# A change to a kernel

A Trainium2 kernel in Tile. Each change is traced through the code before it is run; then its result is given, and at the end why.

## The inputs

From the reference program:

~~~python
D_MODEL = 1024
BATCH = 1
SEQ = 256
DEPTH = 1
CHUNK = 64
Q_BLOCK = 2 * CHUNK
HEAD_DIM = 64
N_FOX_HEADS = 8
N_SB_HEADS = 8
FOX_WIDTH = N_FOX_HEADS * HEAD_DIM
SB_WIDTH = N_SB_HEADS * HEAD_DIM
MIX_WIDTH = FOX_WIDTH + SB_WIDTH
IN_COLS = 3 * FOX_WIDTH + N_FOX_HEADS + 3 * SB_WIDTH
PEER_HEADS = 8
PEER_N_KEYS = 128
PEER_N_EXPERTS = PEER_N_KEYS * PEER_N_KEYS
PEER_TOPK = 16
PEER_D_KEY = 256
PEER_HALF = PEER_D_KEY // 2
PEER_TOKEN_BLOCK = 128
N_MOD = 6
EPS = 1e-6
DEPTH_2 = 2
N_EVEN = (DEPTH_2 + 1) // 2
N_ODD = DEPTH_2 // 2
DIFF_HEADS = 4
DIFF_QK_DIM = 64
DIFF_V_DIM = 2 * DIFF_QK_DIM
ATTN_Q_BLOCK = 128
MOBA_HEADS = 4
MOBA_HEAD_DIM = 128
MOBA_BLOCK = 256
MOBA_TOPK = 3
MOBA_Q_CHUNK = 64
DIFF_QK_W = DIFF_HEADS * 2 * DIFF_QK_DIM
DIFF_V_W = DIFF_HEADS * DIFF_V_DIM
MOBA_W = MOBA_HEADS * MOBA_HEAD_DIM
HY_IN_W = 2 * DIFF_QK_W + DIFF_V_W + 3 * MOBA_W
HY_MIX_W = DIFF_V_W + MOBA_W
GLA_HEADS = 4
GLA_K_W = D_MODEL // 2
GLA_V_W = D_MODEL
GLA_GATE_RANK = 16
def setup_inputs(seed=0):
    out = dict(first_inputs(seed))
    for name, value in second_inputs(seed + 1).items():
        if name != "x":
            out[name + "_2"] = value
    return out
def setup_inputs(seed=0):
    import zlib
    import numpy as np
    out = dict(_drawn_inputs(seed))
    spreads = {}
    factors = {'diff_lambda_2': 4.63, 'diff_subln_2': 8.0, 'gla_b_gate_2': 8.0, 'gla_norm_2': 8.0}
    for name, (base, spread) in spreads.items():
        noise = np.random.default_rng([zlib.crc32(name.encode()), seed]).standard_normal(out[name].shape)
        drawn = base * np.exp(spread * noise) if base else spread * noise
        out[name] = jnp.asarray(drawn.astype(out[name].dtype))
    for name, factor in factors.items():
        out[name] = (out[name] * factor).astype(out[name].dtype)
    return out
~~~

## The kernel

This version passes the check below. Parts that the changes do not touch are left out, as marked.

~~~python
import math
from contextlib import ExitStack
import concourse.bass as bass
from concourse import act_sets
from concourse import mybir
F32 = mybir.dt.float32
F32R = mybir.dt.float32r
BF16 = mybir.dt.bfloat16
U32 = mybir.dt.uint32
U8 = mybir.dt.uint8
AF = mybir.ActivationFunctionType
ALU = mybir.AluOpType
AX = mybir.AxisListType
P = 128
T = 256
D = 1024
KD = 8
NEG = -1e30
ALPHA = 4 ** 0.25
# ... lines 20 to 26 stand in the diff
HD = 64
LATE = [None, None] + ["wx"] * 4
NBIG = 10
EXP_LN = [s.name for s in act_sets.SETS].index("natural_log_exp_and_others")
_COLS = [("c", 8), ("b_ada", 48), ("g_mix", 8), ("g_ffn", 8), ("g_fox", 1), ("g_sb", 1), ("b_f", 1),
         ("b_gate", 4), ("gla_norm", 2), ("subln", 1), ("mg", 16), ("mb", 16), ("fg", 16), ("fb", 16), ("g_fin", 8)]
_CO = {}
# ... lines 34 to 38 left out
_CC = [("ident", 128), ("foxm", 128), ("sbm", 128), ("negu", 128), ("ones", 128), ("nones", 128),
# ... lines 40 to 43 left out
    _KO[_n] = (_o, _w)
    _o += _w
NCONST = _o
LEVELS = [64, 32, 16, 8, 4, 2, 1, 0]
class Kern:
# ... lines 49 to 55 stand in the diff
        self.n += 1
        return f"{s}_{self.n}"
    def t(self, pool, shape, dt=F32, tag=None, bufs=None):
        return pool.tile(shape, dt, name=self.nm(tag), tag=tag, **({} if bufs is None else {"bufs": bufs}))
    def pa(self):
# ... lines 61 to 68 left out
    def col(self, name, j=0, w=1):
        o, _ = _CO[name]
        return self.cols[:, o + j:o + j + w]
    def cst(self, name):
        o, w = _KO[name]
        return self.const[:, o:o + w]
    def load(self, src):
        raw = self.t(self.pw, [P, 1024], F32, "raw", bufs=4)
        self.loaded = self.nc.sync.dma_start(raw, src)
        return raw
# ... lines 79 to 88 stand in the diff
        else:
# ... lines 90 to 110 stand in the diff
               for k in range(KD)]
        self.last = ins[-1]
        return ins
    def rows(self, acc, W, XT, tb, first, last, halves=(0, 1)):
        mm = self.nc.tensor.matmul
        xh = XT[0][:, tb * P:(tb + 1) * P]
        xl = XT[1][:, tb * P:(tb + 1) * P]
        ops = [(xh, W[0]), (xh, W[1]), (xl, W[0])]
        ins = []
        for i, (x, w) in enumerate(ops):
            for hf in halves:
                ins.append(mm(acc[hf], x, w[:, hf * 512:(hf + 1) * 512], start=first and i == 0, stop=last and i == 2))
        return ins
    def rows_exact(self, acc, W, x, first, last):
        for hf in range(2):
            self.nc.tensor.matmul(acc[hf], x, W[:, hf * 512:(hf + 1) * 512], start=first, stop=last)
    def modulate(self, X, blocks, a, b, back):
        nc = self.nc
        for g in range(0, KD, 4):
            tp = self.pg()
            for j in range(4):
                nc.tensor.transpose(tp[:, j * P:(j + 1) * P], blocks[g + j], self.cst("ident"))
            for j in range(4):
                k, src = g + j, tp[:, j * P:(j + 1) * P]
                if j % 2:
                    nc.vector.tensor_scalar(X[:, k, :], src, a[:, k:k + 1], b[:, k:k + 1], op0=ALU.mult, op1=ALU.add)
                else:
                    nc.scalar.activation(X[:, k, :], src, AF.Identity, scale=a[:, k:k + 1], bias=b[:, k:k + 1])
        for g in range(0, KD, 4):
            tp = self.pg()
            for j in range(4):
                nc.tensor.transpose(tp[:, j * P:(j + 1) * P], X[:, g + j, :], self.cst("ident"))
            nc.scalar.copy(back[:, g * P:(g + 4) * P], tp)
    def accumulate(self, num, stag, W, X, done, early=0, pin=6, prev=lambda n, tb: ()):
        acc = [[self.pacc() for _ in range(2)] for _ in range(2)]
        held, begun = [], []
        for n in range(num):
            x = X(n)
            l = n - (num - stag)
            w = W(n, l if l >= 0 else None)
# ... lines 151 to 154 left out
            self.after(front[0], prev(n, 0))
            begun += front
            if early and n == early - 1:
                self.after(begun[6], self.turned)
            if early - 1 <= n < num - stag:
                for n, w, x in held:
                    self.after(self.rows(acc[1], w, x, 1, n == 0, n == num - 1)[0], prev(n, 1))
                held = []
        self.turned, self.front = [], front[-1]
        if done:
            done(0, acc[0])
        for hf in range(2):
            for j, (n, w, x) in enumerate(held):
                mm = self.rows(acc[1], w, x, 1, n == 0, n == num - 1, (hf,))[0]
                self.after(mm, prev(n, 1))
                if hf and j == pin:
                    self.after(mm, self.turned)
# ... lines 172 to 190 stand in the diff
            for tb in range(2):
                ts = slice(tb * P, (tb + 1) * P)
                for b, W in held:
                    for k in range(2):
                        xh, xl = X[0][:, 2 * b + k, ts], X[1][:, 2 * b + k, ts]
                        begun.append(mm(acc[tb], xh, W[0][:, k, :], start=b + k == 0, stop=False))
                        begun.append(mm(acc[tb], xh, W[1][:, k, :], start=False, stop=False))
                        begun.append(mm(acc[tb], xl, W[0][:, k, :], start=False, stop=b == 3 and k == 1))
            held = []
        self.after(begun[8], self.turned)
        for tb in range(2):
            put(tb, acc[tb])
    def rsqrt(self, v, n, r=None):
# ... lines 204 to 211 left out
        if r is not None:
# ... lines 213 to 215 left out
        nc.vector.scalar_tensor_tensor(out, t, 1.5, z, op0=ALU.add, op1=ALU.mult)
        return out
    def xtiles(self):
        return (self.t(self.px, [P, KD, T], F32R, "xh"), self.t(self.px, [P, KD, T], F32R, "xl"))
    def transpose_split(self, X, blocks, tb, ks, a, b=None):
        nc = self.nc
        hi, lo = X
        ts = slice(tb * P, (tb + 1) * P)
        for g in range(0, len(ks), 4):
            tp = self.pg()
            for j in range(g, min(g + 4, len(ks))):
                self.turned.append(nc.tensor.transpose(tp[:, (j - g) * P:(j - g + 1) * P], blocks[j], self.cst("ident")))
            n = min(4, len(ks) - g)
            f = self.t(self.ps, [P, 4, P], F32, "xf", bufs=2)
            for j in range(n):
                k = ks[g + j]
                src = tp[:, j * P:(j + 1) * P]
# ... lines 233 to 242 left out
            kk = slice(ks[g], ks[g] + st * (n - 1) + 1, st)
# ... lines 244 to 249 left out
    def cut(self, x):
        return [x[:, k * P:(k + 1) * P] for k in range(KD)]
    def exp_ln_tables(self, prev):
        nc = self.nc
        load = nc.scalar.add_instruction(mybir.InstLoadActFuncSet(
            name=nc.get_next_instruction_name(), ins=[], outs=[], act_func_set_id=EXP_LN))
        self.after(load, prev)
    def after(self, ins, prev):
        for p in prev:
            self.tc.add_manual_dep(ins.ins, p.ins.name, mybir.DependencyInfo(
                mybir.DependencyClass.NoSync, mybir.DependencyReason.DATA), reason="order")
    def rms_rows(self, x, eps, out):
# ... lines 262 to 266 left out
        nc.vector.tensor_scalar(v, ss, 1.0 / D, eps, op0=ALU.mult, op1=ALU.add)
        r = self.rsqrt(v, 1)
        nc.vector.tensor_scalar(out, x, r, None, op0=ALU.mult)
    def bcast_row(self, src):
        b = self.t(self.pq, [P, D], F32, "bc", bufs=2)
        self.nc.sync.dma_start(b, src.to_broadcast([P, D]))
        return b
    def run(self, upto=99):
        nc, tc = self.nc, self.tc
        PS = bass.MemoryType.PSUM
        with ExitStack() as es:
# ... lines 278 to 284 left out
            self.psg = pool("psg", 2, space=PS)
            self.psc = pool("psc", 4, space=PS)
            self.pd = pool("pd", 1, space=bass.MemoryType.DRAM)
            self.setup()
# ... lines 289 to 295 stand in the diff
                for n, phase in enumerate((self.hybrid, lambda: self.ffn(0), self.gla, lambda: self.ffn(1))):
                    if upto < 3 + n:
                        return
                    with tc.tile_pool(name=f"p{n}", bufs=1) as self.pe:
                        phase()
    def setup(self):
        nc, A = self.nc, self.A
# ... lines 303 to 307 left out
        for tb in range(2):
# ... lines 309 to 314 left out
    def mod_steps(self, j, acc):
        nc = self.nc
        for k, w in enumerate(self.pairs(self.A["w_ada"][j // 5])):
            if k == 0:
                nc.vector.tensor_scalar(acc, w, self.cs[:, k:k + 1], None, op0=ALU.mult)
            else:
                nc.vector.scalar_tensor_tensor(acc, w, self.cs[:, k:k + 1], acc, op0=ALU.mult, op1=ALU.add)
# ... lines 322 to 325 left out
    def mod_affine(self, g, a, b):
        nc = self.nc
        for n, o in ((0, b), (1, a)):
            m = self.t(self.ps, [P, 8], F32, "m8")
            for k, w in enumerate(self.pairs(self.A["w_ada_t"][1, :, n])):
                self.mod_dot(w, m[:, k:k + 1])
                if k < KD - 1:
# ... lines 333 to 340 left out
    def mod_bcast_steps(self, j, out, acc):
        nc = self.nc
        nc.sync.dma_start(out, self.A["b_ada"][0:1, j * 1024:(j + 1) * 1024].to_broadcast([P, D]))
        for k, _ in enumerate(self.mod_steps(j, acc)):
            if k == KD - 1:
                for hf in range(2):
                    ps = self.pg()
                    nc.tensor.matmul(ps, self.cst("ones"), acc[:, hf * 512:(hf + 1) * 512], start=True, stop=True)
                    nc.vector.tensor_tensor(out[:, hf * 512:(hf + 1) * 512], ps, out[:, hf * 512:(hf + 1) * 512], ALU.add)
            yield
    def first_block(self, es):
        nc, tc, A = self.nc, self.tc, self.A
        mixing = self.tc.tile_pool(name="pe", bufs=1, side="right")
        self.pe = self.ph = mixing.__enter__()
        self.nh = 2
        self.cs = self.t(self.pc, [P, 8], F32, "cs")
        self.cb = self.t(self.po, [P, D], F32, "xt", bufs=2)
        silu = nc.scalar.activation(self.cs, self.col("c", 0, 8), AF.Silu)
        self.exp_ln_tables([silu])
        for hf in range(2):
            ps = self.pacc()
            for r in range(4):
                nc.tensor.matmul(ps[:, r * P:(r + 1) * P], self.cs[:, 4 * hf + r:4 * hf + r + 1].to_broadcast([P, P]),
                                 self.cst("ident"), start=True, stop=True)
            nc.vector.tensor_copy(self.cb[:, hf * 512:(hf + 1) * 512], ps)
        xn = []
        for tb in range(2):
            o = self.t(self.pe, [P, D], F32, "gt") if tb else self.t(self.po, [P, D], F32, "xn")
            self.rms_rows(self.x[tb], 1e-6, o)
            xn.append(o)
        nc.vector.tensor_copy(self.identb, self.cst("ident"))
        nc.vector.tensor_copy(self.foxmb, self.cst("foxm"))
        nc.vector.tensor_copy(self.sbmb, self.cst("sbm"))
        xT = self.t(self.pe, [P, KD, T], F32, "V")
        for tb in range(2):
            for g in range(0, KD, 4):
                tp = self.pacc()
                for j in range(4):
                    nc.tensor.transpose(tp[:, j * P:(j + 1) * P], xn[tb][:, (g + j) * P:(g + j + 1) * P], self.cst("ident"))
                (nc.vector.tensor_copy if g else nc.scalar.copy)(xT[:, g:g + 4, tb * P:(tb + 1) * P],
                                                                 tp.rearrange("p (k t) -> p k t", k=4))
        X = self.xtiles()
        vacc = [[self.pacc() for _ in range(2)] for _ in range(2)]
        quad = [self.pa(), self.pa()]
        sc1 = self.t(self.pe, [P, 8], F32, "sc1")
        nc.vector.tensor_scalar(sc1, self.col("b_ada", 8, 8), 1.0, None, op0=ALU.add)
# ... lines 387 to 394 stand in the diff
            nc.vector.tensor_tensor(ab[:, 0:1], mp[:, 0:1], self.col("b_ada", k), ALU.add)
            nc.vector.scalar_tensor_tensor(ab[:, 1:2], mp[:, 1:2], sc1[:, k:k + 1], self.col("g_mix", k),
                                           op0=ALU.add, op1=ALU.mult)
            f = self.t(self.po, [P, T], F32, "w1", bufs=NW1)
# ... lines 399 to 402 left out
            if k % 2 == 0:
                qw = [w.rearrange("p (k q n) -> p k q n", k=2, q=4) for w in self.wblock(A["w_in_q"][k // 2])]
            for q in range(4):
# ... lines 406 to 408 left out
                kw = dict(skip_group_check=True)
                mm(out, L[0], xk[0], start=k == 0 and q % 2 == 0, stop=False, **kw)
                mm(out, L[0], xk[1], start=False, stop=False, **kw)
                mm(out, L[1], xk[0], start=False, stop=k == KD - 1, **kw)
            W = self.load(A["w_in_v"][k])
            for tb in range(2):
                self.rows_exact(vacc[tb], W, f[:, tb * P:(tb + 1) * P], k == 0, k == KD - 1)
        def ft(i):
            ps = self.pa()
            self.feat(ps[:, :T], A["w_in_f"][i], X)
            return ps[:, :T]
        def qtile(ps):
            qs = [self.t(self.pe, [P, 2, P], F32, f"q{tb}", bufs=(8 if tb else 3)) for tb in range(2)]
            for tb in range(2):
                for j in range(2):
                    nc.scalar.mul(qs[tb][:, j, :], ps[:, tb * P:(tb + 1) * P], self.cst("qm")[:, j:j + 1])
            return qs
        def ktile(ps):
            k = self.t(self.pe, [P, T], F32, "kt", bufs=8)
            nc.scalar.copy(k, ps)
            return k
        z = self.t(self.pe, [16, T], F32, "fz")
        nc.vector.tensor_scalar(z, quad[0][0:16, :T], self.col("b_f")[0:16], None, op0=ALU.add)
# ... lines 432 to 445 left out
        V = self.t(self.pe, [P, 2, D], F32, "V")
        for tb in range(2):
            for hf in range(2):
                (nc.vector.tensor_copy if hf else nc.scalar.copy)(V[:, tb, hf * 512:(hf + 1) * 512], vacc[tb][hf])
        V = [V[:, 0], V[:, 1]]
        a2, b2 = (self.t(self.pc, [P, 8], F32, n) for n in ("a2", "b2"))
        gt1 = self.t(self.pe, [P, D], F32, "gt")
        def mods():
            yield from self.mod_affine("g_ffn", a2, b2)
            yield from self.mod_bcast_steps(2, gt1, self.t(self.po, [P, D], F32, "xn"))
        def unit(i, tb, Y, pool, tpool):
# ... lines 457 to 463 left out
            self.mix_norm(i, o[:, :256], S, Y)
            yield
        order = [0, 4, 1, 5, 2, 6, 3, 7]
        def out_proj(tb, Y):
            acc = [self.pacc() for _ in range(2)]
            ws = self.pairs(A["w_out"]) if tb == 0 else (self.load(A["w_out"][n]) for n in range(KD))
            for n, (k, W) in enumerate(zip(order, ws)):
                self.rows_exact(acc, W, Y[:, k, :], n == 0, n == KD - 1)
            x = self.x[tb]
            y = self.t(self.po, [P, D], F32, "xn")
            for hf in range(2):
                sl = slice(hf * 512, (hf + 1) * 512)
                nc.vector.tensor_tensor(y[:, sl], acc[hf], gt1[:, sl], ALU.mult)
                nc.vector.tensor_tensor(x[:, sl], y[:, sl], x[:, sl], ALU.add)
            o = self.t(self.po, [P, D], F32, "xn")
            self.rms_rows(x, 1e-6, o)
            if tb == 0:
                self.X2 = self.t(self.px, [P, 2, KD, P], F32, "xh")
# ... lines 482 to 497 stand in the diff
        X2 = [out_proj(0, Y0), None]
        self.xt = xt
        qt = {}
        def query(tb, g):
# ... lines 502 to 520 stand in the diff
            for i in range(4):
                yield from unit(i, 1, Y1, self.pa, self.pacc)
            X2[1] = out_proj(1, Y1)
            mixing.__exit__(None, None, None)
            self.ph = es.enter_context(tc.tile_pool(name="ph", bufs=1, side="right", reuse_waits="tile"))
# ... lines 526 to 531 left out
        def done(tb, acc):
            x = self.x[tb]
            y = self.t(self.po, [P, D], F32, "xn")
            for hf in range(2):
                sl = slice(hf * 512, (hf + 1) * 512)
                nc.vector.tensor_tensor(y[:, sl], acc[hf], gt2[:, sl], ALU.mult)
                nc.vector.tensor_tensor(y[:, sl], y[:, sl], x[:, sl], ALU.add)
            self.rms_rows(y, 1e-6, x)
            self.transpose_split(self.X3, self.cut(x), tb, range(KD), lambda k: self.col("g_fin", k))
# ... lines 541 to 543 left out
        rest, routed, acc, self.slot = second(), {}, {}, 0
        self.pex = None
        self.turned = []
        query(0, 0)
        for n in range(2):
            for _ in route(n):
                pass
        gt2 = self.t(self.po, [P, D], F32, "gt2")
        gate = self.mod_bcast_steps(5, gt2, self.t(self.po, [P, D], F32, "ex", bufs=NEX))
        for _ in range(KD - 1):
            next(gate)
        for g in range(1, 4):
            query(0, g)
        next(gate)
        for n in range(16):
            tb, h = divmod(n, 8)
            if h == 0:
                acc[tb] = [self.pacc() for _ in range(2)]
            nxt = route(n + 2) if n < 14 else iter(())
            for step, _ in enumerate(self.experts(tb, *routed.pop(n), acc[tb], h == 0, h == 7)):
                if step % PACE[0] == PACE[1]:
                    next(rest, None)
                next(nxt, None)
            for _ in nxt:
                pass
            if h == 7:
                if tb == 0:
                    self.turned = []
                    self.X3 = self.xtiles()
# ... lines 573 to 578 stand in the diff
        per = lambda t: t.rearrange("p (h d) -> p h d", h=4)
        m = self.t(self.pe, [P, 256], F32, "mix", bufs=2)
        nc.scalar.activation(m, o, AF.Square)
        ss = self.t(self.ps, [P, 8], F32, "hss")[:, :4]
        nc.vector.tensor_reduce(ss, per(m), AX.X, ALU.add)
        v = self.t(self.ps, [P, 8], F32, "hv")[:, :4]
        nc.vector.scalar_tensor_tensor(v, S, 1e-6, S, op0=ALU.mult, op1=ALU.mult)
        nc.vector.scalar_tensor_tensor(v, ss, 1.0 / HD, v, op0=ALU.mult, op1=ALU.add)
        f = self.rsqrt(v, 4)
        nc.vector.tensor_tensor(per(m), per(o), f.unsqueeze(2).to_broadcast([P, 4, HD]), ALU.mult)
        tp = self.pg()
        for kind in range(2):
            nc.tensor.transpose(tp[:, kind * P:(kind + 1) * P], m[:, kind * P:(kind + 1) * P], self.cst("ident"))
        for kind, gain in enumerate((self.col("g_fox"), self.col("g_sb"))):
            k, src = i + 4 * kind, tp[:, kind * P:(kind + 1) * P]
            nc.scalar.mul(Y[:, k, :], src, gain)
    def pair_av(self, o, c, p, V, c0, tb, first):
        for kb in range(tb + 1):
            ins = self.nc.tensor.matmul(o[:, c:c + HD], p[:, kb * P:(kb + 1) * P], V[kb][:, c0:c0 + HD], start=not first,
                                        stop=kb == tb, skip_group_check=True)
            self.after(ins, first)
            first = first or [ins]
        return first
    def fox_pair(self, i, tb, q, k, V, F2, o, S, pool, tpool, first):
        nc = self.nc
        mm = nc.tensor.matmul
        kw = dict(skip_group_check=True)
        Fq, Fk = F2
        w, ts = (tb + 1) * P, slice(tb * P, (tb + 1) * P)
        L = pool()
        for j in range(2):
            h, c = 2 * i + j, j * w
            F = self.t(self.pe, [16, T], F32, "Fh", bufs=2)
            nc.scalar.mul(F[:, :w], Fk[:, :w], self.cst("e8")[0:16, h:h + 1])
            mm(L[:, c:c + w], q[:, j, :], k[:, :w], start=j == 0, stop=False, **kw)
            mm(L[:, c:c + w], Fq[:, ts], F[:, :w], start=False, stop=False, **kw)
            mm(L[:, c + tb * P:c + w], self.identb, self.foxmb, start=False, stop=True, **kw)
# ... lines 616 to 621 left out
        tp = tpool()
        for n in range(2 * (tb + 1)):
            nc.tensor.transpose(tp[:, n * P:(n + 1) * P], p[:, n * P:(n + 1) * P], self.cst("ident"))
# ... lines 625 to 628 left out
    def sb_pair(self, i, tb, q, k, V, F2, o, S, pool, tpool, first):
        nc = self.nc
        mm = nc.tensor.matmul
        kw = dict(skip_group_check=True)
# ... lines 633 to 654 left out
    def head_norm(self, o, eps, out, r=None):
        nc = self.nc
        _, a, h, dh = o.shape
        nh = a * h
# ... lines 659 to 683 left out
    def probs_t(self, p, pool=None):
        nc = self.nc
        tp = (pool or self.pg)()
        for i in range(3):
            nc.tensor.transpose(tp[:, i * P:(i + 1) * P], p[:, i * P:(i + 1) * P], self.cst("ident"))
# ... lines 689 to 691 left out
    def av(self, o, pt, V, c0, w, c, step, first):
        mm = self.nc.tensor.matmul
        kw = dict(skip_group_check=True)
# ... lines 695 to 707 left out
    def top16(self, src, vals, idx):
        nc = self.nc
        w = self.t(self.po, [P, 256], F32, "w1", bufs=NW1)[:, :src.shape[1]]
        nc.vector.max(vals[:, 0:8], src)
        nc.vector.max_index(idx[:, 0:8], vals[:, 0:8], src)
        nc.vector.match_replace(w, vals[:, 0:8], src, NEG)
        nc.vector.max(vals[:, 8:16], w)
        nc.vector.max_index(idx[:, 8:16], vals[:, 8:16], w)
    def route(self, h, q, routed, n):
        nc = self.nc
        keys = self.t(self.po, [P, 256], F32, "keys", bufs=2)
        nc.sync.dma_start(keys, self.A["keys"][:, h * 256:(h + 1) * 256])
        ps = self.pg()
        for p in range(2):
            self.scores = nc.tensor.matmul(ps[:, p * P:(p + 1) * P], q[p], keys[:, p * P:(p + 1) * P], start=True, stop=True)
        sc = self.t(self.po, [P, 256], F32, "w1", bufs=NW1)
        nc.scalar.copy(sc, ps[:, 0:256])
        hv = self.t(self.po, [P, 2, 16], F32, "hv2", bufs=2)
        hx = self.t(self.po, [P, 2, 16], U32, "hx", bufs=2)
# ... lines 727 to 730 left out
        cand = self.t(self.po, [P, 16, 16], F32, "w1", bufs=NW1)
        nc.vector.tensor_tensor(cand, hv[:, 0, :].unsqueeze(2).to_broadcast([P, 16, 16]),
                                hv[:, 1, :].unsqueeze(1).to_broadcast([P, 16, 16]), ALU.add)
        tv = self.t(self.po, [P, 16], F32, "tv", bufs=2)
        tp = self.t(self.po, [P, 16], U32, "tp", bufs=2)
        self.top16(cand.rearrange("p a b -> p (a b)"), tv, tp)
        yield
        pos = self.t(self.po, [P, 2, 16], U32, "pos", bufs=2)
        nc.vector.tensor_scalar(pos[:, 0, :], tp, 4, None, op0=ALU.logical_shift_right)
        nc.vector.tensor_scalar(pos[:, 1, :], tp, 15, None, op0=ALU.bitwise_and)
        io = self.cst("iota16")
        I = self.t(self.po, [P, 2, 16], F32, "I", bufs=2)
        for p in range(2):
            m = self.t(self.po, [P, 16, 16], F32, "w1", bufs=NW1)
            nc.vector.tensor_tensor(m, io.unsqueeze(1).to_broadcast([P, 16, 16]),
                                    pos[:, p, :].unsqueeze(2).to_broadcast([P, 16, 16]), ALU.is_equal)
# ... lines 747 to 755 stand in the diff
        nc.scalar.activation(gate, tv, AF.Exp, bias=nm, accum_out=s)
        nc.vector.reciprocal(s, s)
        nc.vector.tensor_scalar(gate, gate, s, None, op0=ALU.mult)
        routed[n] = ids, gate
    def experts(self, tb, ids, gate, acc, first, last):
        nc = self.nc
        for j0 in range(0, 16, GQ):
            yield
            d = self.t(self.po, [P, GQ], F32, "d", bufs=4)
            rows = []
            for j in range(GQ):
                self.slot += 1
                own = self.pex is None or self.slot % (NEX + NEX2) < NEX
                r = self.t(self.po if own else self.pex, [P, 2 * D], F32, "ex", bufs=NEX if own else NEX2)
                nc.gpsimd.indirect_dma_start(out=r, out_offset=None, in_=self.A["ex"],
                                             in_offset=bass.IndirectOffsetOnAxis(ap=ids[:, j0 + j:j0 + j + 1], axis=0))
# ... lines 772 to 775 left out
            a = self.t(self.po, [P, GQ], F32, "ga", bufs=4)
            nc.scalar.activation(a, d, AF.Gelu)
            nc.vector.tensor_tensor(a, a, gate[:, j0:j0 + GQ], ALU.mult)
            for j in range(GQ):
                dg = self.t(self.po, [P, P], F32, "dg", bufs=NDG)
                self.dg = nc.scalar.mul(dg, self.cst("ident"), a[:, j:j + 1])
                for hf in range(2):
                    nc.tensor.matmul(acc[hf], dg, rows[j][:, D + hf * 512:D + (hf + 1) * 512],
                                     start=first and j0 + j == 0, stop=last and j0 + j == 15)
    def residual_norm(self, n, l, final=False):
# ... lines 786 to 789 left out
        X = None if final else self.xtiles()
        gc, bc = ("mg", "mb") if n == 0 else ("fg", "fb")
        def done(tb, acc):
# ... lines 793 to 795 left out
            for hf in range(2):
                sl = slice(hf * 512, (hf + 1) * 512)
                nc.vector.scalar_tensor_tensor(y[:, sl], x[:, sl], ALPHA, acc[hf], op0=ALU.mult, op1=ALU.add)
                nc.vector.bn_stats(st[:, hf, :], y[:, sl])
# ... lines 800 to 802 left out
            nc.vector.tensor_scalar(v, mv[:, 1:2], 1e-5, None, op0=ALU.add)
            if final:
                for hf in range(2):
                    sl = slice(hf * 512, (hf + 1) * 512)
                    nc.vector.scalar_tensor_tensor(y[:, sl], y[:, sl], mv[:, 0:1], g[:, sl], op0=ALU.subtract, op1=ALU.mult)
                r = self.rsqrt(v, 1)
                for hf in range(2):
                    sl = slice(hf * 512, (hf + 1) * 512)
                    nc.vector.scalar_tensor_tensor(y[:, sl], y[:, sl], r, b[:, sl], op0=ALU.mult, op1=ALU.add)
                    nc.sync.dma_start(self.A["out"][0, tb * P:(tb + 1) * P, sl], y[:, sl])
                return
            r = self.rsqrt(v, 1)
            nc.vector.tensor_scalar(y, y, mv[:, 0:1], r, op0=ALU.subtract, op1=ALU.mult)
# ... lines 816 to 823 stand in the diff
    def values(self, srcs, X):
        nc = self.nc
        acc = self.token_major(srcs, X, early=3)
        V = []
        for tb in range(2):
            v = self.t(self.pe, [P, D], F32, "V", bufs=2)
            for hf in range(2):
                (nc.vector.tensor_copy if hf else nc.scalar.copy)(v[:, hf * 512:(hf + 1) * 512], acc[tb][hf])
            V.append(v)
        return V
    def rope(self, n, X, tab):
        nc = self.nc
        ps = self.pa()
        for r in range(2):
            self.feat(ps[:, r * T:(r + 1) * T], self.A["hy_f"][n + r], X)
        src = ps.rearrange("p (r t) -> p r t", r=2)
        cs = self.t(self.pe, [P, 2, 2, T], F32, "big", bufs=NBIG)
        for s in range(2):
# ... lines 842 to 849 stand in the diff
        L = pool()
        kw = dict(skip_group_check=True)
        q, k = q[p0:p0 + w], k[p0:p0 + w]
        for r in range(2):
            mm(L[:, 0:128], q[:, r, 0:128], k[:, r, 0:128], start=r == 0, stop=False, **kw)
            mm(L[:, 128:384], q[:, r, 128:256], k[:, r, :], start=False, stop=False, **kw)
        self.masked = self.causal_mask(L)
        return L
    def hybrid(self):
        nc, A = self.nc, self.A
        X = self.X3
# ... lines 861 to 867 stand in the diff
        nc.sync.dma_start(tab.rearrange("p a t -> p (a t)"), A["rope"])
        lm = self.t(self.pe, [P, 4, 64], F32, "lam")
        nc.sync.dma_start(lm.rearrange("p a t -> p (a t)"), A["lam"].to_broadcast([P, 256]))
        pr = self.t(self.pe, [P, 2, 64], F32, "lamp")
# ... lines 872 to 874 left out
        nc.vector.tensor_reduce(ls, pr, AX.X, ALU.add)
        nc.scalar.activation(ls, ls, AF.Exp)
        lam = self.t(self.pe, [P, 1], F32, "lam1")
        nc.vector.scalar_tensor_tensor(lam, ls[:, 0:1], 0.8 - 0.6 * math.exp(0.0), ls[:, 1:2], op0=ALU.add, op1=ALU.subtract)
        td, tm = (tab[:, 0, :], tab[:, 1, :]), (tab[:, 2, :], tab[:, 3, :])
        V = self.values([A["hy_v"][kk] for kk in range(KD)], X)
        Y = [self.t(self.pe, [P, KD, T], F32R, f"y{n}") for n in range(2)]
        sub = self.t(self.pe, [P, 1], F32, "sub8")
        nc.vector.tensor_scalar(sub, self.col("subln"), 1.0 - (0.8 - 0.6 * math.exp(0.0)), None, op0=ALU.mult)
        one = self.cst("ones")[:, 0:1]
        outs, made = [A["hy_out"][k * P:(k + 1) * P, :] for k in range(KD)], {}
        def split(*kk):
            made.update((k, self.wblock(outs[k], tag="wx")) for k in kk)
        for n in range(2):
            if n:
                split(4, 5)
# ... lines 891 to 898 left out
            for tb in range(2):
                self.transpose_split(Y, [m[:, tb, 0, :], m[:, tb, 1, :]], tb, [2 * n, 2 * n + 1], lambda k: sub)
        for n in range(2):
            if n == 0:
                split(6, 7)
# ... lines 904 to 917 left out
        self.X4, done = self.residual_norm(0, 0)
        turned, masked = self.turned[-1], self.masked
        self.token_major(outs, Y, LATE, done, made=made,
                         prev=lambda n, tb: {'.': [], 'B': [masked], 'D': [av], 'E': [turned], 'F': [self.front] if tb and n > 1 else []}['..BBBB....DEFF..'[8 * tb + n]])
    def diff_head(self, h, q, k, V, lam, od, first):
        nc = self.nc
        ps, rs = [], []
# ... lines 925 to 937 left out
    def ffn(self, l):
        nc, A = self.nc, self.A
        X = self.X4
        NF, STAG = 32, 8
        def up(f):
# ... lines 943 to 948 left out
            hi = self.t(self.pe, [P, T], F32R, "fh", bufs=STAG + 2)
            lo = self.t(self.pe, [P, T], F32R, "fl2", bufs=STAG + 2)
            nc.scalar.copy(hi, s)
            nc.vector.tensor_sub(lo, s, hi.bitcast(F32))
            return hi, lo
        h4 = [self.t(self.pe, [P, 4, T], F32R, f"h{n}") for n in range(2)]
        def put(tb, ps):
# ... lines 956 to 958 left out
            tp = self.pg()
            for j in range(4):
                nc.tensor.transpose(tp[:, j * P:(j + 1) * P], r[:, j, :], self.cst("ident"))
            src = tp.rearrange("p (f t) -> p f t", f=4)
            hi, lo = (t[:, :, tb * P:(tb + 1) * P] for t in h4)
            nc.scalar.copy(hi, src)
            nc.vector.tensor_sub(lo, src, hi.bitcast(F32))
        self.head(A[f"w1h_{l}"], X, put)
        ahead = [(h4[0][:, j, :], h4[1][:, j, :]) for j in range(4)]
        made = [4]
        def h(f):
            if f == 3:
                self.run_late()
            while made[0] < (NF if f >= NF - STAG - 1 else max(f + 2, 6)):
                ahead.append(up(made[0]))
                made[0] += 1
            return ahead[f]
        def W(f, late):
            return self.wblock(A[f"w2_{l}"][f], tag=None if late is None else ("wx", "wy")[late % 2])
        self.X4, done = self.residual_norm(1, l, final=l == 1)
        self.accumulate(NF, STAG, W, h, done, pin=0)
    def gla(self):
        nc, A = self.nc, self.A
        mm = nc.tensor.matmul
        X = self.X4
        keep = lambda: self.t(self.pe, [P, 8, P], F32, "keep", bufs=6)
        temp = lambda: self.t(self.pe, [P, 8, P], F32, "temp", bufs=3)
        flat = lambda t: t.rearrange("p a b -> p (a b)")
# ... lines 987 to 993 stand in the diff
        kx = [keep(), keep()]
        qx = [self.t(self.pe, [P, 8, 64], F32, "qx", bufs=2) for _ in range(2)]
        on = temp()
        nc.gpsimd.memset(on, 1.0)
# ... lines 998 to 1000 left out
        V = self.values([A["gla_v"][kk] for kk in range(KD)], X)
        def ft(n):
            ps = self.pa()
            self.feat(ps[:, :T], A["gla_f"][n], X)
            return ps
        lr = self.t(self.pe, [P, T], F32, "ge", bufs=2)[0:16]
        nc.scalar.copy(lr, ft(0)[0:16, :T])
# ... lines 1008 to 1017 left out
        nc.vector.scalar_tensor_tensor(z, z, 0.0, l, op0=ALU.min, op1=ALU.subtract)
        nc.vector.tensor_tensor_scan(flat(b), flat(on), flat(z), 0.0, ALU.mult, ALU.add)
        for n in range(4):
            nc.scalar.copy(flat(k[:, 2 * n:2 * n + 2, :]), ft(5 + n)[:, :T])
        self.run_late()
        Y = [self.t(self.pe, [P, KD, T], F32R, f"y{n}") for n in range(2)]
        gate = [self.t(self.pq, [P, 4, T], F32, "y", bufs=2) for _ in range(2)]
        def gates(kk, prev=()):
            ps = self.pa()
            self.after(self.feat(ps[:, :T], A["gla_r"][kk], X)[0], prev)
# ... lines 1028 to 1031 left out
            nc.vector.scalar_tensor_tensor(e, ps[:, :T], 0.0, e, op0=ALU.min, op1=ALU.subtract)
            nc.scalar.activation(e, e, AF.Exp)
            nc.vector.scalar_tensor_tensor(gate[kk // 4][:, kk % 4, :], ps[:, :T], self.col("gla_norm", kk % 2), e,
                                           op0=ALU.mult, op1=ALU.mult)
        outs, made = [A["gla_out"][kk * P:(kk + 1) * P, :] for kk in range(KD)], {}
        for n, s in enumerate(LEVELS):
            if s:
                E = temp()
# ... lines 1040 to 1047 stand in the diff
                nc.vector.tensor_tensor(v(K)[:, :, 0, :], v(k)[:, :, 0, :], v(E)[:, :, 0, :], ALU.mult)
            else:
                Q, K = q, k
            for hf in range(2):
                ps = self.pg()
                w = 64 if s else P
                for u in range(4):
                    mm(ps[:, u * w:(u + 1) * w], K[:, 4 * hf + u, :], Q[:, 4 * hf + u, :], start=True, stop=True)
                late = lambda t: t.rearrange("p u (c r s) -> p u c r s", r=2, s=s)[:, :, :, 1, :] if s else t
                src = ps[:, :4 * w].rearrange("p (u t) -> p u t", u=4)
                nc.vector.copy_predicated(late(att[:, 4 * hf:4 * hf + 4, :]),
                                          late(masks[:, n:n + 1, :]).to_broadcast([P, 4] + ([w // s, s] if s else [w])),
                                          src.rearrange("p u (c s) -> p u c s", s=s) if s else src)
# ... lines 1061 to 1072 stand in the diff
        nc.vector.tensor_tensor(e4[:, :, 1, :], e4[:, :, 1, :], q4[:, :, 1, :], ALU.mult)
        ps = self.pacc()
        for h in range(4):
            mm(ps[:, h * P:(h + 1) * P], e4[:, h, 0, :], e4[:, h, 1, :], start=True, stop=True)
        cross = self.t(self.pe, [P, 512], F32, "cross")
        nc.scalar.copy(cross, ps)
        mixed, avs = {}, []
        for pr in range(2):
            for tb in range(2):
                o = self.pacc()
                for hh in range(2):
                    h = 2 * pr + hh
                    sl = o[:, hh * 256:(hh + 1) * 256]
                    vs = slice(h * 256, (h + 1) * 256)
# ... lines 1087 to 1093 left out
        for pr in range(2):
            if pr:
                for kk in range(4, 8):
                    gates(kk, [avs[{6: 3, 7: 3}[kk]]] if kk in {6: 3, 7: 3} else ())
            for tb in range(2):
                m = mixed[pr, tb]
                tp = self.pg()
                ks = slice(4 * pr, 4 * pr + 4)
                ts = slice(tb * P, (tb + 1) * P)
                for j in range(4):
                    nc.tensor.transpose(tp[:, j * P:(j + 1) * P], m[:, j * P:(j + 1) * P], self.cst("ident"))
                f = self.t(self.ps, [P, 4, P], F32, "xf", bufs=2)
                nc.vector.tensor_tensor(f, tp.rearrange("p (k t) -> p k t", k=4), gate[pr][:, :, ts], ALU.mult)
# ... lines 1107 to 1113 stand in the diff
    c = np.zeros((P, NCONST), np.float32)
    def put(name, v):
        o, w = _KO[name]
        c[:, o:o + w] = v
    put("ident", np.eye(P))
    put("foxm", np.where(i[None, :] <= i[:, None], 0.0, NEG))
    put("sbm", np.where(i[:, None] < i[None, :], 0.0, NEG))
    put("negu", np.where(i[:, None] >= i[None, :], -1.0, 0.0))
    put("ones", 1.0)
    put("nones", -1.0)
    put("iota16", np.arange(16, dtype=np.float32)[None, :])
    e8 = np.zeros((P, 8), np.float32)
    e8[:16] = np.tile(np.eye(8), (2, 1))
    put("e8", e8)
# ... lines 1128 to 1131 left out
    put("low", low)
    put("qm", 0.125 * (i[:, None] // 64 == np.arange(2)[None, :]))
    masks = np.zeros((P, len(LEVELS), P), np.float32)
    for n, s in enumerate(LEVELS):
# ... lines 1136 to 1140 left out
        masks[:, n, :] = m
# ... lines 1142 to 1147 left out
    return {"const": c, "masks": masks.reshape(P, -1), "rope": np.ascontiguousarray(tables, dtype=np.float32)}
def _layout(i):
# ... lines 1150 to 1155 left out
    def feat(w):
        n = w.shape[1] // P
        return np.ascontiguousarray(w.reshape(KD, P, n, P).transpose(2, 1, 0, 3)).reshape(n, P, KD * P)
# ... lines 1159 to 1174 left out
    ada = i["w_ada"][0]
# ... lines 1176 to 1182 left out
    order = []
# ... lines 1184 to 1202 left out
    order = []
# ... lines 1204 to 1243 left out
~~~

## The check

Each version is built for the chip and then run in the instruction-level simulator with its race detector on. The run must end, and the outputs must be finite and agree with the reference within bounds. A version can fail by a data race, a semaphore race, a deadlock, NaN or inf, wrong values, a read of memory that it has not written, or a refusal by the build. The simulator fills memory that was never written with NaN and refuses most reads of bytes that still belong to an earlier tile. Tile gives a tile its slot at its first write; tiles of one tag take their slots in the order in which the code first writes them, while other ready work may be reordered; a deadlock over slots is found when the kernel is built. The race detector takes semaphore waits and drains, with what follows from them, as order. Queue order serves between TensorE's matmuls and transposes, except in the row-tile case below; on another engine it does not order a compute instruction's write after an earlier compute instruction's read, whatever the distance. It also counts as data races, when nothing orders them, two engines on one PSUM bank and 32-partition quadrant, reads included; two matmuls from different row tiles of one tiling mode into one bank and quadrant; and two Pool instructions in which different Q7 cores both read or both write the same 16 partitions, the cores being counted from each operand's start partition. A wait on an engine's compute instruction covers its earlier compute instructions. Most reads of SBUF or PSUM bytes last written under another tensor's name are refused, padding included.

## Change 1, to the kernel above

~~~diff
--- before.py
+++ after.py
@@ -20,7 +20,7 @@
 NEX = 7
 NEX2 = 4
 GQ = 2
-PACE = (3, 1)
+PACE = (2, 1)
 NW1 = 4
 NDG = 6
 NATT = 4
@@ -49,7 +49,7 @@
     def __init__(self, nc, tc, A):
         self.nc, self.tc, self.A = nc, tc, A
         self.n = 0
-        self.rr, self.share = 0, 1 << 30
+        self.loaded = None
         self.turned = []
         self.late = []
     def nm(self, s):
@@ -79,10 +79,12 @@
     def pairs(self, src):
         for n in range(0, src.shape[0], 2):
             w = self.t(self.po, [P, 2, 1024], F32, "ex", bufs=NEX)
-            self.nc.sync.dma_start(w, src[n:n + 2].rearrange("n p d -> p n d"))
+            ins = self.nc.sync.dma_start(w, src[n:n + 2].rearrange("n p d -> p n d"))
+            if self.loaded:
+                self.after(ins, [self.loaded])
             yield w[:, 0]
             yield w[:, 1]
-    def split(self, raw, lo_eng=None, tag=None, bufs=8):
+    def split(self, raw, tag=None, bufs=8):
         nc = self.nc
         if tag:
             hi, lo = (self.t(self.pq if tag == "wx" else self.pe, [P, 1024], F32R, tag, bufs=bufs) for _ in range(2))
@@ -90,21 +92,18 @@
             hi = self.t(self.ph, [P, 1024], F32R, "wh", bufs=self.nh)
             lo = self.t(self.ph, [P, 1024], F32R, "wl", bufs=self.nh)
         nc.scalar.copy(hi, raw)
-        if lo_eng is None:
-            self.rr += 1
-            lo_eng = nc.gpsimd if self.rr % self.share == 0 else nc.vector
-        lo_eng.tensor_sub(lo, raw, hi.bitcast(F32))
+        nc.vector.tensor_sub(lo, raw, hi.bitcast(F32))
         return hi, lo
-    def wblock(self, src, lo_eng=None, tag=None, bufs=8):
-        return self.split(self.load(src), lo_eng, tag, bufs)
+    def wblock(self, src, tag=None, bufs=8):
+        return self.split(self.load(src), tag, bufs)
     def mm3(self, out, L, R, start, stop):
         mm = self.nc.tensor.matmul
         ins = mm(out, L[0], R[0], start=start, stop=False)
         mm(out, L[0], R[1], start=False, stop=False)
         mm(out, L[1], R[0], start=False, stop=stop)
         return ins
-    def feat(self, out, src, X, lo_eng=None):
-        hi, lo = self.wblock(src, lo_eng)
+    def feat(self, out, src, X):
+        hi, lo = self.wblock(src)
         hv = hi.rearrange("p (k n) -> p k n", k=KD)
         lv = lo.rearrange("p (k n) -> p k n", k=KD)
         ins = [self.mm3(out, (hv[:, k, :], lv[:, k, :]), (X[0][:, k, :], X[1][:, k, :]), k == 0, k == KD - 1)
@@ -172,19 +171,19 @@
         if done:
             done(1, acc[1])
         return acc
-    def token_major(self, srcs, X, tags=(), done=None, order=None, lo_eng=None, made={}, **kw):
+    def token_major(self, srcs, X, tags=(), done=None, order=None, made={}, **kw):
         order = order or list(range(len(srcs)))
         def W(n, l):
             if n in made:
                 return made[n]
-            return self.wblock(srcs[order[n]], lo_eng, None if l is None else tags[l])
+            return self.wblock(srcs[order[n]], None if l is None else tags[l])
         return self.accumulate(len(srcs), len(tags), W, lambda n: (X[0][:, order[n], :], X[1][:, order[n], :]), done, **kw)
-    def head(self, src, X, put, lo_eng=None):
+    def head(self, src, X, put):
         mm = self.nc.tensor.matmul
         acc = [self.pacc() for _ in range(2)]
         held, begun = [], []
         for b in range(4):
-            W = [w.rearrange("p (k n) -> p k n", k=2) for w in self.wblock(src[b], lo_eng)]
+            W = [w.rearrange("p (k n) -> p k n", k=2) for w in self.wblock(src[b])]
             held.append((b, W))
             if b < 2:
                 continue
@@ -289,7 +288,7 @@
             with tc.tile_pool(name="po", bufs=1) as self.po:
                 self.pq = self.po
                 self.first_block(es)
-            self.share, self.nh = 3, 3
+            self.nh = 3
             if upto < 3:
                 return
             with tc.tile_pool(name="pq", bufs=1) as self.pq:
@@ -387,8 +386,8 @@
         ada = [w for k in range(2) for w in self.pairs(A["w_ada_t"][0, k])]
         for k in range(KD):
             mp = self.t(self.ps, [P, 2], F32, "m2", bufs=3)
-            if k > 1:
-                ada += list(self.pairs(A["w_ada_t"][0, k]))
+            if 1 <= k < KD - 1:
+                ada += list(self.pairs(A["w_ada_t"][0, k + 1]))
             for n in range(2):
                 self.mod_dot(ada[2 * k + n], mp[:, n:n + 1])
             ab = self.t(self.pe, [P, 2], F32, "ab", bufs=3)
@@ -482,16 +481,20 @@
             X2 = self.X2[:, tb]
             self.modulate(X2, self.cut(o), a2, b2, xt[tb])
             return X2
-        steps, ahead = mods(), [0, 8, 8, 8]
+        steps = mods()
+        def ahead(n):
+            for _ in range(n):
+                next(steps, None)
         Y0 = self.t(self.po, [P, KD, P], F32, "xt", bufs=2)
         for i in range(4):
             if i:
                 heads[i, 0] = [qtile(ft(4 * i - 3)), ktile(ft(4 * i - 2))]
+                ahead(4)
                 heads[i, 1] = [qtile(ft(4 * i - 1)), ktile(ft(4 * i))]
+                ahead(4)
             else:
                 heads[i, 1] = [sq0, ktile(ft(0))]
-            for _ in range(ahead[i]):
-                next(steps)
+                ahead(4)
             for _ in unit(i, 0, Y0, self.pacc, self.pacc):
                 pass
         xt = [self.t(self.po, [P, D], F32, "xt", bufs=2) for _ in range(2)]
@@ -502,19 +505,21 @@
             ps = self.pa()
             blocks = A["w_query"][4 * g:4 * g + 4]
             ws = self.pairs(blocks) if tb == 0 and g else (self.load(blocks[b]) for b in range(4))
-            for b in range(4):
-                W = next(ws).rearrange("p (k n) -> p k n", k=2)
-                for k in range(2):
-                    m = nc.tensor.matmul(ps, X2[tb][:, 2 * b + k, :], W[:, k, :], start=b + k == 0, stop=b == 3 and k == 1)
-                    if tb == 0 and g and b + k == 0:
+            W = [w.rearrange("p (k n) -> p k n", k=2) for w in ws]
+            for hf in ((slice(0, 256), slice(256, 512)) if tb == g == 0 else (slice(0, 512),)):
+                for k in range(KD):
+                    m = nc.tensor.matmul(ps[:, hf], X2[tb][:, k, :], W[k // 2][:, k % 2, hf], start=k == 0 and hf.start == 0,
+                                         stop=k == KD - 1, skip_group_check=True)
+                    if tb == 0 and g and k == 0:
                         self.after(m, [self.scores])
             r = self.t(self.po, [P, 4, P], F32, "qr")
-            nc.scalar.copy(r, ps.rearrange("p (f n) -> p f n", f=4))
             tp = self.pg()
-            for j in range(4):
-                nc.tensor.transpose(tp[:, j * P:(j + 1) * P], r[:, j, :], self.cst("ident"))
             q = self.t(self.po, [P, 4, P], F32, "qt", bufs=5)
-            nc.scalar.copy(q, tp.rearrange("p (f t) -> p f t", f=4))
+            for f in ((slice(0, 2), slice(2, 4)) if tb == g == 0 else (slice(0, 4),)):
+                nc.scalar.copy(r[:, f], ps.rearrange("p (f n) -> p f n", f=4)[:, f])
+                for j in range(f.start, f.stop):
+                    nc.tensor.transpose(tp[:, j * P:(j + 1) * P], r[:, j, :], self.cst("ident"))
+                nc.scalar.copy(q[:, f], tp.rearrange("p (f t) -> p f t", f=4)[:, f])
             qt[tb, g] = q
         def second():
             Y1 = self.t(self.px, [P, KD, P], F32, "xl")
@@ -573,6 +578,7 @@
                 else:
                     self.exp_ln_tables([self.dg])
                 done(tb, acc[tb])
+                self.turned = []
         self.ring.__exit__(None, None, None)
     def mix_norm(self, i, o, S, Y):
         nc = self.nc
@@ -747,9 +753,9 @@
             nc.vector.tensor_tensor(m, m, hx[:, p, :].unsqueeze(1).to_broadcast([P, 16, 16]), ALU.mult)
             nc.vector.tensor_reduce(I[:, p, :], m, AX.X, ALU.add)
             yield
-        ids = self.t(self.po, [P, 16], U32, "ids", bufs=4)
+        ids = self.t(self.po, [P, 16], U32, "ids", bufs=3)
         nc.vector.scalar_tensor_tensor(ids, I[:, 0, :], 128.0, I[:, 1, :], op0=ALU.mult, op1=ALU.add)
-        gate = self.t(self.po, [P, 16], F32, "gate", bufs=4)
+        gate = self.t(self.po, [P, 16], F32, "gate", bufs=3)
         nm = self.t(self.po, [P, 1], F32, "gneg", bufs=2)
         nc.vector.tensor_scalar(nm, tv[:, 0:1], -1.0, None, op0=ALU.mult)
         s = self.t(self.po, [P, 1], F32, "gsum", bufs=2)
@@ -816,8 +822,8 @@
             self.transpose_split(X, self.cut(y), tb, range(KD), lambda k: self.col(gc, 8 * l + k),
                                  lambda k: self.col(bc, 8 * l + k))
             def affine():
-                nc.gpsimd.tensor_tensor(x, y, g, ALU.mult)
-                nc.gpsimd.tensor_tensor(x, x, b, ALU.add)
+                nc.vector.tensor_tensor(x, y, g, ALU.mult)
+                nc.vector.tensor_tensor(x, x, b, ALU.add)
                 self.tap(("d_xm" if n == 0 else "d_xf") + str(l), lambda o: o[tb * P:(tb + 1) * P, :], x)
             self.late.append(affine)
         return X, done
@@ -842,8 +848,8 @@
             nc.vector.tensor_tensor(cs[:, s], src, tab[s].unsqueeze(1).to_broadcast([P, 2, T]), ALU.mult)
         c, s = cs[:, 0], cs[:, 1]
         o = self.t(self.pe, [P, 2, T], F32, "big", bufs=NBIG)
-        nc.gpsimd.tensor_tensor(o[:, 0, :], c[:, 0, :], s[:, 1, :], ALU.subtract)
-        nc.gpsimd.tensor_tensor(o[:, 1, :], c[:, 1, :], s[:, 0, :], ALU.add)
+        nc.vector.tensor_tensor(o[:, 0, :], c[:, 0, :], s[:, 1, :], ALU.subtract)
+        nc.vector.tensor_tensor(o[:, 1, :], c[:, 1, :], s[:, 0, :], ALU.add)
         return o
     def rope_logits(self, q, k, p0, w, pool):
         mm = self.nc.tensor.matmul
@@ -861,7 +867,7 @@
         gf = self.bcast_row(A["g_final"])
         def scale_x():
             for tb in range(2):
-                nc.gpsimd.tensor_tensor(self.x[tb], self.x[tb], gf, ALU.mult)
+                nc.vector.tensor_tensor(self.x[tb], self.x[tb], gf, ALU.mult)
                 self.tap("d_x2", lambda o: o[tb * P:(tb + 1) * P, :], self.x[tb])
         self.late.append(scale_x)
         tab = self.t(self.pe, [P, 4, T], F32, "big", bufs=NBIG)
@@ -987,7 +993,7 @@
         masks = self.t(self.pe, [P, 8, P], U8, "masks")
         mf = temp()
         nc.sync.dma_start(flat(mf), A["masks"])
-        nc.gpsimd.tensor_copy(masks, mf)
+        nc.vector.tensor_copy(masks, mf)
         gup = self.t(self.pe, [16, 512], F32, "gup")
         nc.sync.dma_start(gup, A["gla_up"])
         b, q, k, att = keep(), keep(), keep(), keep()
@@ -1040,8 +1046,8 @@
                 v = lambda t: flat(t).rearrange("p (c r s) -> p c r s", r=2, s=s)
                 nb = 1024 // (2 * s)
                 mid = v(b)[:, :, 0, s - 1:s].to_broadcast([P, nb, s])
-                nc.gpsimd.tensor_tensor(v(E)[:, :, 0, :], mid, v(b)[:, :, 0, :], ALU.subtract)
-                nc.gpsimd.tensor_tensor(v(E)[:, :, 1, :], v(b)[:, :, 1, :], mid, ALU.subtract)
+                nc.vector.tensor_tensor(v(E)[:, :, 0, :], mid, v(b)[:, :, 0, :], ALU.subtract)
+                nc.vector.tensor_tensor(v(E)[:, :, 1, :], v(b)[:, :, 1, :], mid, ALU.subtract)
                 nc.scalar.activation(E, E, AF.Exp, scale=1.0 / 16.0)
                 Q, K = qx[n % 2], kx[n % 2]
                 nc.vector.tensor_tensor(flat(Q).rearrange("p (c s) -> p c s", s=s), v(q)[:, :, 1, :], v(E)[:, :, 1, :], ALU.mult)
@@ -1061,12 +1067,12 @@
             if n % 2:
                 gates(n // 2)
             for kk in {6: (4, 5), 7: (6, 7)}.get(n, ()):
-                made[kk] = self.wblock(outs[kk], None if kk % 2 else nc.gpsimd, "wx")
+                made[kk] = self.wblock(outs[kk], "wx")
         E = temp()
         b4 = b.rearrange("p (h r) t -> p h r t", r=2)
         e4 = E.rearrange("p (h r) t -> p h r t", r=2)
-        nc.gpsimd.tensor_tensor(e4[:, :, 0, :], b4[:, :, 0, P - 1:P].to_broadcast([P, 4, P]), b4[:, :, 0, :], ALU.subtract)
-        nc.gpsimd.tensor_copy(e4[:, :, 1, :], b4[:, :, 1, :])
+        nc.vector.tensor_tensor(e4[:, :, 0, :], b4[:, :, 0, P - 1:P].to_broadcast([P, 4, P]), b4[:, :, 0, :], ALU.subtract)
+        nc.vector.tensor_copy(e4[:, :, 1, :], b4[:, :, 1, :])
         nc.scalar.activation(E, E, AF.Exp, scale=1.0 / 16.0)
         q4, k4 = (t.rearrange("p (h r) t -> p h r t", r=2) for t in (q, k))
         nc.vector.tensor_tensor(e4[:, :, 0, :], e4[:, :, 0, :], k4[:, :, 0, :], ALU.mult)
@@ -1107,7 +1113,7 @@
                 nc.scalar.copy(Y[0][:, ks, ts], f)
                 nc.vector.tensor_sub(Y[1][:, ks, ts], f, Y[0][:, ks, ts].bitcast(F32))
         self.X4, done = self.residual_norm(0, 1)
-        self.token_major(outs, Y, LATE, done, lo_eng=nc.gpsimd, made=made)
+        self.token_major(outs, Y, LATE, done, made=made)
 def _constants():
     import numpy as np
     i = np.arange(P)
~~~

### Trace

**Step 1. Hunks in order.**
- `PACE` goes from (3, 1) to (2, 1): how often `second()` advances inside `experts`.
- `rr` and `share` go; `self.loaded = None` arrives.
- `pairs`: each "ex" DMA gains an order edge after the last "raw" DMA.
- `split`, `wblock`, `feat`, `token_major`, `head`: `lo_eng` goes, and the subtract is always on VectorE.
- `ada` prefetch moves one trip earlier ("ex", 7 slots).
- `ahead`: mods steps are spread as 4, 4+4, 4+4, 4+4.
- `query`: all four weights are taken first; for tb = g = 0 the bank `ps` is filled in two halves, and `r`, `tp`, `q` in two halves.
- `self.turned = []` after each `done`.
- "ids" and "gate" go from 4 slots to 3.
- GpSimd elementwise work moves to VectorE (affine, rope, scale_x, masks, levels, e4).
- Two callers in gla drop their engine argument.

**Step 2. Signatures.** Do positional arguments still land? `wblock(src, tag=None, bufs=8)` gets `"wx"` in `self.wblock(outs[kk], "wx")`, which is the tag. In `token_major`, `None if l is None else tags[l]` is second, also the tag. `split(self.load(src), tag, bufs)` matches. Printed `feat` calls pass three arguments. Calls in omitted lines cannot be seen.

**Step 3. `self.loaded`.** Its first read is in `first_block`'s `ada`. If no load has happened it is None and the `if` skips it; `load` then assigns it at every call. The edge goes from a later "ex" DMA back to an earlier SP DMA. Could this close a cycle? The raw DMA waits for a raw slot held by an earlier raw tile. In the `ada` loop, raw tiles are read by `split` or `rows_exact`, traced at once. In the head stage, raw waits on `split`, that on the two wh/wl slots, those on `feat` matmuls, and those on `qtile` copies. "q0" has 3 slots and each trip adds two, released by `unit(i, 0)`, which was traced before the next trip. Every link points backwards, so there is no cycle.

**Step 4. `ada` indices.** Start: two calls give entries 0 to 3. Trip k=0 adds none and reads 0 and 1. Trip 1 adds pairs(2), entries 4 and 5, and reads 2 and 3. Trip 6 adds pairs(7), entries 14 and 15. Trip 7 adds none and reads 14 and 15. Two or three "ex" tiles are live of 7. The indices agree with what was loaded.

**Step 5. Mods count.** The old code called `next(steps)` 24 times without a default, so at least 24 yields exist. The new calls are 4 + 3·8 = 28 with a default. Does the work finish before `out_proj(0, Y0)` reads `gt1`, a2 and b2? The new count exceeds the old one that sufficed, so yes. By the printed structure the broadcast takes 8 yields at the end; if affine takes 16, it begins in trip 2 and ends in trip 3. Its `acc` is "xn": the old xn was read by the early transposes, and the next printed xn is in `out_proj`. "gt" likewise held xn[1], already transposed. Lines 457 to 463 of `unit` are left out; the printed pairs and `mix_norm` use neither tag.

**Step 6. `query` weights.** For tb=0, g>0, `pairs` gives two tiles and four views of [P,1024], each cut to [P,2,512]. `W[k // 2][:, k % 2, hf]` with k=0, 3, 7 gives blocks 0, 1, 3 and sub-blocks 0, 1, 1, the old 2b+k. Otherwise four "raw" tiles are live of exactly four. No fifth raw is written before their matmuls, so that closes. While `gate` is suspended after 7 steps, "ex" holds `acc` and the fourth pair; five slots remain for two query tiles at a time, released by matmuls traced before the next query.

**Step 7. Halves in one bank.** First half: k=0 has start true, which clears the bank's bits and overwrites columns 0 to 255. Second half: `start=k == 0 and hf.start == 0` is false at k=0. Are the bits of columns 256 to 511 clear? The Trainium skill on PSUM says first_mm clears the whole 2 KiB bank, and matmuls set bits only on their own columns. So k=0 overwrites and k=1 to 7 add. With a single slice, hf.start is 0 and start is true. The values are right.

**Step 8. The split copies.** ScalarE copies tp columns 0 to 255 into q, then TensorE transposes into columns 256 to 511 of the same bank. Would that be a bank collision? Both name the one tile `tp`, and Tile orders any same-bank pair of two engines within a tensor, so the transpose waits for the copy. The same holds for `ps`, whose matmuls are all traced before either copy. f=(0,2) and (2,4) write all four blocks of `r` and `q` before `qt[tb, g]` is used.

**Step 9. ids and gate with 3 slots.** Before n=0, routes 0 and 1 are written. During n=0, route 2 takes the third slot. During n=1, route 3 needs the slot of ids 0, whose gathers and gate reads were all traced at n=0. At n=13, route 15 reuses 12's slot. Live tiles are n, n+1, n+2: three. Fits.

**Step 10. PACE.** Over the eight yields of `j0`, the old hits were 1, 4, 7; the new are 1, 3, 5, 7. So `second` runs ahead sooner: 24 advances before n=6 instead of 18, and `route(8)` finds `qt[1, 0]`. Could an early query hurt? "qt" has 5 slots: `query(1, 3)` takes the slot of qt[0,2], read last by route 5, which begins at n=3. If it is traced at n=2, its copy waits while holding one of two psg banks. Route 5's scores need one psg bank and its own keys, not that q, so it can proceed as ready work. The yields at lines 526 to 531 are left out, so the exact trip is unknown. PSUM "psc": acc[0] takes 2, `out_proj(1)` 2, of 4.

**Step 11. `turned` cleared.** Does anything index it while empty? `turned = self.turned[-1]` in hybrid comes after its `transpose_split` calls, which append. `self.after(x, [])` adds nothing. These edges were NoSync ordering only; data reads of X3 keep their own waits.

**Step 12. VectorE moves.** All operands are SBUF and start at partition 0, so no two inputs differ in quadrant. Level s=64: E view [P,8,64] with mid broadcast [P,8,64]; s=1: [P,512,1]. For e4, [P,4,128] on both sides. masks U8 from F32 0/1 is a plain cast. The two halves together write all of E before Exp. `x` in place in affine has an identical pattern, so no partial overlap. In gates and splits, `lo` reads `hi` written by ScalarE, a tracked dependency. The removed Pool instructions leave no hand-written waits.

**Step 13. Weighing.** No fault follows from the printed lines. The riskiest new access is the second-half matmul without start in `query(0, 0)`, closed by `start=k == 0 and hf.start == 0` with the whole-bank clear. The leftover risk is a slot cycle from the faster pace or the new DMA edges, in lines left out. The forecast is a pass.

Verdict before the run: it passes the check (chance of passing: 84 in 100).

### Result

The version passed the check. It also gave the right result on a Trainium2 chip.

## Why change 1 passed

A near version deadlocked:

~~~text
DeadlockException: Deadlock detected!
Tile bc_2753_10583 (needed by I-10584, InstDMACopy from kernel.py::271) is waiting for a slot of tag 'bc' of pool 'pq' (bufs=2); all of that tag's slots are held by bc_2691_10267, bc_2692_10269.
Tile wh_2630_9986 (needed by I-9988, InstTensorCopy from kernel.py::94) is waiting for a slot of tag 'wh' of pool 'ph' (bufs=3); all of that tag's slots are held by wh_2614_9918, wh_2617_9924, wh_2627_9980.
Tile raw_2683_10212 (needed by I-10213, InstDMACopy from kernel.py::77) is waiting for a slot of tag 'raw' of pool 'pw' (bufs=4); all of that tag's slots are held by raw_2629_9984, raw_2668_10098, raw_2673_10136, raw_2678_10174.
[cut]
~~~

From that version to this one:

~~~diff
--- before.py
+++ after.py
@@ -1068,5 +1068,5 @@
                 gates(n // 2)
             for kk in {6: (4, 5), 7: (6, 7)}.get(n, ()):
-                made[kk] = self.wblock(outs[kk], None, "wx")
+                made[kk] = self.wblock(outs[kk], "wx")
         E = temp()
         b4 = b.rearrange("p (h r) t -> p h r t", r=2)
~~~

Dropping `lo_eng` moves every positional argument after `src` of `wblock(self, src, tag=None, bufs=8)`, so a stale call can fill the wrong parameter without an error. The call in gla is `made[kk] = self.wblock(outs[kk], "wx")`. "wx" lands in `tag`, and `split` takes the tiles from pool `pq`. Blocks 4 to 7 need 4·2 = 8 tiles, and `bufs=8` gives 8 slots to hold until the final `token_major`.

The near version kept `None, "wx"`. There `tag` is None and "wx" lands in `bufs`, which `split` ignores without a tag. The blocks then take `wh`/`wl` from `ph`, with `self.nh = 3`. Their readers come only in `token_major`, traced after all four are made. `made[4]` and `made[5]` hold two slots, `gates` passes through the third, and `made[6]` takes it. `made[7]` finds none.

The message fits: `wh_2630` waits while `wh_2614`, `wh_2617` and `wh_2627` hold all three, and `raw_2629` stays held because the copy that reads it cannot run. That these are the four made blocks is likely, since names carry no block number; the spacing of three per `wblock` (raw, hi, lo) agrees. The rule is the message's: a tile waits for a slot of its tag. No program comes of it. This version passed the simulator and, separately, gave the right result on the chip.

The trace in hindsight. The forecast was right. Step 2 decided it: it tested where "wx" lands after `lo_eng` is removed, which is the near version's only difference. It did not count the slots behind that tag, 8 tiles against 8. Step 13 named another access as riskiest, the second-half matmul, which is sound by the whole-bank clear.

Step 10 assumed eight yields of `experts` with lines inside its loop left out, and guessed at slot order; step 5 placed the broadcast in its trips by an assumed sixteen affine yields, though its conclusion rests on 28 calls against 24, and step 2 could not see calls in omitted lines. The pass settles the doubts about a slot cycle from the faster pace and from the new DMA edges.

To carry over. When a parameter is removed from the middle of a signature, bind every positional call again, and where an argument chooses a tile tag, count the tiles held until their last reader against that tag's slots.
